# A change to a kernel

A Trainium2 kernel in raw Bass. Each change is traced through the code before it is run; then its result is given, and at the end why.

## The inputs

From the reference program:

~~~python
D_MODEL = 1024
BATCH = 1
SEQ = 2048
DEPTH = 1
DEC_BATCH = 8
DEC_SEQ = 8
PAST_LEN = 2048
PAGE_SIZE = 128
HEAD_DIM = 64
MIX_WIDTH = D_MODEL
A_WIDTH = 3 * MIX_WIDTH // 8
A_HEADS = A_WIDTH // HEAD_DIM
B_WIDTH = 3 * MIX_WIDTH // 8
B_HEADS = B_WIDTH // HEAD_DIM
B_KV_HEADS = B_HEADS // 3
B_KV_WIDTH = B_KV_HEADS * HEAD_DIM
C_WIDTH = MIX_WIDTH - A_WIDTH - B_WIDTH
A_PATTERNS = ((128, 1), (512, 4), (2048, 16))
A_MAX_WINDOW = 2048
B_WINDOW = 128
CONV_WIDTH = 3
FF_DIM = 4 * D_MODEL
NUM_BUCKETS = 32
MAX_DISTANCE = 2048
BLOCK = 128
EPS = 1e-6
SCALE = 1.0 / math.sqrt(HEAD_DIM)
_IN_SIZES = (A_WIDTH, A_WIDTH, A_WIDTH, B_WIDTH, B_KV_WIDTH, B_KV_WIDTH, C_WIDTH, C_WIDTH, C_WIDTH)
IN_WIDTH = sum(_IN_SIZES)
IN_SPLITS = tuple(int(s) for s in np.cumsum(_IN_SIZES)[:-1])
kernel_name = 'hybrid_dilated_swa_conv_decoder_step'
_drawn_inputs = setup_inputs
def setup_inputs(seed: int = 0) -> dict:
    key = jax.random.key(seed)
    ks = jax.random.split(key, 20)
    f32 = jnp.float32
    buf_a = min(A_MAX_WINDOW, PAST_LEN)
    buf_b = min(B_WINDOW, PAST_LEN)
    def nrm(k, shape, s=1.0):
        return s * jax.random.normal(k, shape, f32)
    return {
        'x_prompt': nrm(ks[0], (BATCH, SEQ, D_MODEL)),
        'x_sample': nrm(ks[1], (DEC_BATCH, DEC_SEQ, D_MODEL)),
        'cache_a_k': nrm(ks[2], (DEPTH, DEC_BATCH, buf_a, A_HEADS, HEAD_DIM)),
        'cache_a_v': nrm(ks[3], (DEPTH, DEC_BATCH, buf_a, A_HEADS, HEAD_DIM)),
        'cache_b_k': nrm(ks[4], (DEPTH, DEC_BATCH, buf_b, B_KV_HEADS, HEAD_DIM)),
        'cache_b_v': nrm(ks[5], (DEPTH, DEC_BATCH, buf_b, B_KV_HEADS, HEAD_DIM)),
        'state_conv': nrm(ks[6], (DEPTH, DEC_BATCH, CONV_WIDTH - 1, C_WIDTH)),
        'w_in': nrm(ks[7], (DEPTH, D_MODEL, IN_WIDTH), D_MODEL ** -0.5),
        'w_out': nrm(ks[8], (DEPTH, MIX_WIDTH, D_MODEL), MIX_WIDTH ** -0.5),
        'conv_w': nrm(ks[9], (DEPTH, CONV_WIDTH, C_WIDTH), 0.5),
        'b_sinks': nrm(ks[10], (DEPTH, B_HEADS)),
        'rel_bias': nrm(ks[11], (NUM_BUCKETS, A_HEADS + B_HEADS), 0.5),
        'g_mix_pre': 1.0 + nrm(ks[12], (DEPTH, D_MODEL), 0.1),
        'g_mix_post': 1.0 + nrm(ks[13], (DEPTH, D_MODEL), 0.1),
        'w_up': nrm(ks[14], (DEPTH, D_MODEL, FF_DIM), D_MODEL ** -0.5),
        'w_down': nrm(ks[15], (DEPTH, FF_DIM, D_MODEL), FF_DIM ** -0.5),
        'g_mlp_pre': 1.0 + nrm(ks[16], (DEPTH, D_MODEL), 0.1),
        'g_mlp_post': 1.0 + nrm(ks[17], (DEPTH, D_MODEL), 0.1),
    }
def setup_inputs(seed=0):
    import zlib
    import numpy as np
    out = dict(_drawn_inputs(seed))
    spreads = {}
    factors = {}
    for name, (base, spread) in spreads.items():
        noise = np.random.default_rng([zlib.crc32(name.encode()), seed]).standard_normal(out[name].shape)
        drawn = base * np.exp(spread * noise) if base else spread * noise
        out[name] = __import__('jax').numpy.asarray(drawn.astype(out[name].dtype))
    for name, factor in factors.items():
        out[name] = (out[name] * factor).astype(out[name].dtype)
    return out
~~~

## The kernel

This version passes the check below. Parts that the changes do not touch are left out, as marked.

~~~python
from contextlib import ExitStack
import math
import numpy as np
import concourse.bass as bass
from concourse import mybir
F32 = mybir.dt.float32
F32R = mybir.dt.float32r
ALU = mybir.AluOpType
ACT = mybir.ActivationFunctionType
AX = mybir.AxisListType.X
P = 128
D = 1024
SEQ = 2048
DEC_B, DEC_T = 8, 8
DEC = DEC_B * DEC_T
TOK = SEQ + DEC
TILES = SEQ // P
HD = 64
AH, BH, KVH = 6, 6, 2
AW = AH * HD
BW = BH * HD
KVW = KVH * HD
CW = D - AW - BW
PAST = 2048
BWIN = 128
IN_W = 3 * AW + BW + 2 * KVW + 3 * CW
FBLK = IN_W // P
DBLK = D // P
FF = 4 * D
EPS = 1e-6
SCALE = HD ** -0.5
MASKED = -1e30
BUCKETS = 32
AQ0, AK0, AV0, BQ0, BK0, BV0, CB0, CC0, CX0 = 0, 3, 6, 9, 12, 13, 14, 16, 18
GRP = 352
NGRP = TOK // GRP
assert NGRP * GRP == TOK
def apart(engine):
    engine.nop(nofuse=True)
def f32(ap):
# ... lines 41 to 47 stand in the diff
    def __exit__(self, *exc):
        self.ctx.__exit__(*exc)
        if self.within is None:
            self.nc.clear_and_free_semaphores(self.semaphores)
            self.nc.all_engine_barrier()
    def sb(self, name, shape, dt=F32):
        return self.ctx.enter_context(self.nc.sbuf_tensor(f"{self.name}_{name}", shape, dt))
    def banks(self, name, n):
        return [self.ctx.enter_context(self.nc.psum_tensor(f"{self.name}_{name}{i}", [P, 512], F32)) for i in range(n)]
    def sem(self, name):
        self.semaphores.append(self.nc.alloc_semaphore(f"{self.name}_{name}"))
        return self.semaphores[-1]
# ... lines 60 to 66 stand in the diff
    frm = cache[:, DEC_T * width:].rearrange("b (x n) -> b x n", x=pieces)
    to = out[:, 0:(rows - DEC_T) * width].rearrange("b (x n) -> b x n", x=pieces)
    engine.dma_start(to[b], frm[b]).then_inc(done, 16)
REACH = PAST + 2 * DEC_T
NEAR_COLS = 3 * P
NEAR_FIRST = P - 1
FAR_COLS = 5 * P
FAR_FIRST = P - 1
PART_W = HD + 2
def project(nc, d):
    ORDER = (CC0, CX0, CB0, CC0 + 1, CX0 + 1, CB0 + 1, BK0, BV0, AK0, AK0 + 1, AK0 + 2, AV0, AV0 + 1, AV0 + 2,
             BQ0, BQ0 + 1, BQ0 + 2, AQ0, AQ0 + 1, AQ0 + 2)
    KV_FIRST, KV_BLOCKS = 6, 8
    COLS = ((0, 424), (424, 424), (848, 424), (1272, 424), (1696, 416))
    NG = len(COLS)
    XT = TILES + 1
    X_SLOTS = 8
    SPREAD = 4
    NSPREAD = -(-XT // SPREAD)
    ROWS = 4
    SOURCES = ([("far_exact", c, min(512, REACH - c)) for c in range(0, REACH, 512)] + [("near", 0, NEAR_COLS)] +
               [("far", c, FAR_COLS // 2) for c in (0, FAR_COLS // 2)])
    NCHUNK = len(SOURCES)
    assert sorted(ORDER) == list(range(FBLK)) and COLS[-1][0] + COLS[-1][1] == TOK
    def rows_of(t):
        return DEC if t == TILES else P
    EARLY = 3
    EARLY_TILES = EARLY * SPREAD
    def squared_by_act(t):
        return t % 2 == 0 and t < EARLY_TILES
    def squares_before(t):
        return sum(squared_by_act(y) == squared_by_act(t) for y in range(t))
    ACT_SQUARES = sum(squared_by_act(t) for t in range(XT))
    def spread_chunk(c):
        return (c * SPREAD * P, SPREAD * P) if c < NSPREAD - 1 else (SEQ, DEC)
# ... lines 102 to 124 left out
    with Phase(nc, "pj") as ph:
# ... lines 126 to 208 left out
        block = ph.block()
# ... lines 210 to 236 left out
        @block.sync
# ... lines 238 to 291 left out
        @block.gpsimd
# ... lines 293 to 311 left out
        @block.tensor
# ... lines 313 to 416 left out
        @block.scalar
# ... lines 418 to 513 left out
        @block.vector
        def _(dve):
# ... lines 516 to 530 left out
            def invert(stage, first, last):
                dve.wait_ge(rms_ready, stage + 1)
                nc.vector.reciprocal(rstd[:, first:last], rms[:, first:last]).then_inc(rstd_ready, 1)
                dve.wait_ge(rstd_ready, stage + 1)
                dve.wait_ge(turned_ready, 2 * last)
                for c in range(first // SPREAD, -(-last // SPREAD)):
                    n = spread_chunk(c)[1]
                    m = min(n, P)
                    to = diag[0:m, c * SPREAD * P:c * SPREAD * P + n].rearrange("p (t m) -> p t m", m=m)
                    shape = [m, n // m, m]
                    by = rstd[0:m, c * SPREAD:c * SPREAD + n // m].unsqueeze(2).to_broadcast(shape)
                    nc.vector.tensor_tensor(to, ident[0:m, 0:m].unsqueeze(1).to_broadcast(shape), by, ALU.mult).then_inc(diag_ready, 1)
# ... lines 543 to 567 left out
            def whole(i):
# ... lines 569 to 571 left out
            def convolve(i):
                c = ORDER[i] - CX0
                cc, cx = proj[:, (i - 1) % 2, :], proj[:, i % 2, :]
                whole(i)
# ... lines 576 to 597 left out
            def gate(i):
                c = ORDER[i] - CB0
                whole(i)
                dve.wait_ge(conv_step, 9 * (c + 1))
                nc.vector.tensor_tensor(conv, conv, proj[:, i % 2, :], ALU.mult).then_inc(conv_done, 1)
            for t in range(XT):
# ... lines 604 to 608 left out
                if t == EARLY_TILES:
                    invert(0, 0, EARLY_TILES)
            invert(1, EARLY_TILES, XT)
# ... lines 612 to 638 left out
def attend(nc, d, keep, early):
# ... lines 640 to 651 left out
    JOBS = [(t, "near") if part == 0 else (t, "far") for t in range(len(HEADS))
            for part in range(2 if HEADS[t][0] == "a" else 1)]
    def part_row(j):
        t, what = JOBS[j]
        kind, h = HEADS[t]
        return 2 * AH + h if kind == "b" else (h if what == "near" else AH + h)
    def near_tile(i):
        lo = max(i - 1, 0)
        keys = slice(lo * P, (i + 1) * P)
        return dict(out=i, queries=slice(i * P, (i + 1) * P), keys=keys, n=(i + 1 - lo) * P, values=range(lo, i + 1))
    def far_tile(g, r):
        at = r * GROUPS * P
        return dict(out=4 * g + r, queries=slice(at + g * P, at + (g + 1) * P), keys=slice(at, at + (g + 1) * P), n=(g + 1) * P,
                    values=[4 * b + r for b in range(g + 1)])
    NEAR_UNITS = [[near_tile(2 * i), near_tile(2 * i + 1)] for i in range(TILES // 2)]
    FAR_UNITS = ([[far_tile(0, r) for r in range(4)]] + [[far_tile(1, r), far_tile(1, r + 1)] for r in (0, 2)] +
                 [[far_tile(g, r)] for g in (2, 3) for r in range(4)])
    UNITS = [(j, u) for j in range(len(JOBS)) for u in (NEAR_UNITS if JOBS[j][1] == "near" else FAR_UNITS)]
    NU = len(UNITS)
    assert all(sum(t["n"] for t in u) <= 512 for _, u in UNITS)
    def units_through_job(j):
        return sum(len(NEAR_UNITS if JOBS[x][1] == "near" else FAR_UNITS) for x in range(j + 1))
    def units_through_head(t):
        return units_through_job(max(j for j in range(len(JOBS)) if JOBS[j][0] == t))
    def units_through_set(k):
        return units_through_head(heads_through_set(k) - 1)
    def far_jobs_before(j):
        return sum(JOBS[x][1] == "far" for x in range(j))
    TILES_THROUGH = [sum(len(u) for _, u in UNITS[:n + 1]) for n in range(NU)]
    RAWS = [(what, t) for t in range(len(HEADS)) for what in (("k", "q") if starts_set(t) else ("q",))]
    RAW = 3
    START = 4 * P
    PIECES = [(x, c) for c in (slice(0, START), slice(START, SEQ)) for x in range(2)]
    def splits_through(x):
        return x + 3
# ... lines 687 to 693 stand in the diff
        k_hi = ph.sb("k_hi", [P, 2, SEQ], F32R)
        k_lo = ph.sb("k_lo", [P, 2, SEQ], F32R)
        q2_far = ph.sb("q2_far", [P, SEQ], F32R)
        k_hi_far = ph.sb("k_hi_far", [P, SEQ], F32R)
        k_lo_far = ph.sb("k_lo_far", [P, SEQ], F32R)
        STAGE = STAGES * TILES * (VW + 1)
        stage = early.space("hx", 0, (STAGES, TILES, VW + 1))
        bias_near = early.space("hx", STAGE, (2, 2 * P))
        v_near = [early.space("hx", STAGE + 4 * P, (TILES, VW)), ph.sb("v_near", [P, TILES, VW])]
        v_far = [ph.sb(f"v_far{x}", [P, TILES, VW]) for x in range(2)]
        bias_far = early.space("y", (PROBS + TURNED) * 512, (2, 4 * P))
        first = ph.sb("first", [P, 1 + BH])
        prob = early.space("y", 0, (PROBS, 512))
        p_t = early.space("y", PROBS * 512, (TURNED, 512))
        bias_rows = early.space("part", 0, (PAST + DEC_T,))[0:QH, :]
        score_ps = ph.banks("score", S_BANKS)
        turn_ps = ph.banks("turn", T_BANKS)
        o_ps = ph.banks("o", O_BANKS)
        sink_in = ph.sem("sink_in")
        first_ready = ph.sem("first_ready")
        ones_ready = ph.sem("ones_ready")
        raw_in = ph.sems("raw_in", RAW)
        raw_used = ph.sem("raw_used")
        far_ready = ph.sem("far_ready")
        start_in = ph.sems("start_in", len(PIECES))
        hi_ready = ph.sem("hi_ready")
        near_in = ph.sems("near_in", 2)
        far_in = ph.sems("far_in", 2)
        bias_near_in = ph.sems("bias_near_in", 2)
        bias_far_in = ph.sems("bias_far_in", 2)
        scored = ph.sem("scored")
        biased = ph.sem("biased")
        exped = ph.sem("exped")
        turned = ph.sem("turned")
        t_copied = ph.sem("t_copied")
        weighed = ph.sem("weighed")
        o_copied = ph.sem("o_copied")
        stored = early.stored
        cache_out = ph.sem("cache_out")
        pt_rows = d["pt"].rearrange("f p t -> (f p) t")
        PW = 3 * AH * (VW + 1)
        block = ph.block()
        @block.sync
        def _(sp):
# ... lines 738 to 753 left out
            def load_values(k):
                kind, h = SETS[k]
                if k >= 2:
                    sp.wait_ge(weighed, units_through_set(k - 2))
# ... lines 758 to 776 left out
            def store(j):
                t, what = JOBS[j]
                sp.wait_ge(o_copied, units_through_job(j))
# ... lines 780 to 789 left out
                    load_raw(RAWS.index((what, t)))
            def load_rest(t):
                load_bias(t)
                if starts_set(t):
                    load_values(set_of(t))
            load_raws(0)
            load_bias(0)
            sp.dma_start(ident[:], d["c_ident"]).then_inc(early.ident_in, 16)
            for x in range(2):
                load_raw(x, 1)
            load_values(0)
            load_raws(1)
            load_rest(1)
            load_raws(2)
            for j in range(len(JOBS)):
                t = JOBS[j][0]
                if j and JOBS[j - 1][0] != t:
                    if t + 1 < len(HEADS):
                        load_rest(t + 1)
                    if t + 2 < len(HEADS):
                        load_raws(t + 2)
                if j:
                    store(j - 1)
                    if j == 1:
                        load_decode_masks(sp, d, keep)
                    if 2 <= j < 2 + DEC_T:
                        load_decode_bias(sp, d, keep, bias_rows, j - 2)
                    if j == 2 + DEC_T:
                        load_decode_keys(sp, d, keep, 0)
                    if j == 4 + DEC_T:
                        load_decode_keys(sp, d, keep, 1)
                    if j == len(JOBS) - 2:
                        sp.wait_ge(raw_used, splits_through(len(RAWS) - 1))
                        load_decode_values(sp, d, early.first_values(), 0, keep.v_first_in)
                    if j <= DEC_B:
# ... lines 825 to 831 stand in the diff
        def _(pool):
            for x in range(2):
                nc.gpsimd.memset(v_near[x][:, :, HD:VW], 1.0).then_inc(ones_ready, 1)
                nc.gpsimd.memset(v_far[x][:, :, HD:VW], 1.0).then_inc(ones_ready, 1)
            nc.gpsimd.memset(keep.own[:], 0.0).then_inc(keep.masks_zeroed, 1)
            nc.gpsimd.memset(keep.pick[:], 0.0).then_inc(keep.masks_zeroed, 1)
            def split(x):
                what, t = RAWS[x]
                pool.wait_ge(raw_in[x % RAW], 32 * ((x + 1) // RAW if x % RAW < 2 else x // RAW + 1))
                from_raw = raw[:, x % RAW, :]
                if what == "q":
                    if t >= 2:
                        pool.wait_ge(scored, units_through_head(t - 2))
                    nc.gpsimd.tensor_copy(q2[:, t % 2, :], from_raw).then_inc(hi_ready, 1)
                    pool.wait_ge(hi_ready, splits_through(x))
                    nc.gpsimd.tensor_tensor(q2[HD:P, t % 2, :], raw[HD:P, x % RAW, :], f32(q2[HD:P, t % 2, :]),
                                            ALU.subtract).then_inc(raw_used, 1)
                    pool.wait_ge(raw_used, splits_through(x))
                else:
                    k = set_of(t)
                    if k >= 2:
                        pool.wait_ge(scored, units_through_set(k - 2))
                    nc.gpsimd.tensor_copy(k_hi[:, k % 2, :], from_raw).then_inc(hi_ready, 1)
                    pool.wait_ge(hi_ready, splits_through(x))
                    nc.gpsimd.tensor_tensor(k_lo[:, k % 2, :], from_raw, f32(k_hi[:, k % 2, :]),
                                            ALU.subtract).then_inc(raw_used, 1)
            def regroup(t):
                k = set_of(t)
                j = JOBS.index((t, "far"))
                if t > BH:
                    pool.wait_ge(scored, units_through_job(j - 2))
                for x, (to, frm) in enumerate(((q2_far, q2[:, t % 2, :]), (k_hi_far, k_hi[:, k % 2, :]), (k_lo_far, k_lo[:, k % 2, :]))):
                    if x == 0:
                        pool.wait_ge(raw_used, splits_through(RAWS.index(("q", t))))
                    nc.gpsimd.tensor_copy(to[:, :].rearrange("p (r n) -> p r n", r=RES),
# ... lines 867 to 874 left out
        @block.tensor
        def _(pe):
# ... lines 877 to 893 left out
                for tile in tiles:
                    out = score_ps[n % S_BANKS][:, at:at + tile["n"]]
                    q, hi, lo = ((q2[:, t % 2, :], k_hi[:, k % 2, :], k_lo[:, k % 2, :]) if what == "near" else
                                 (q2_far, k_hi_far, k_lo_far))
                    pe.matmul(out, q[:, tile["queries"]], hi[:, tile["keys"]], start=True, stop=False)
                    last = pe.matmul(out, q[:, tile["queries"]], lo[:, tile["keys"]], start=False, stop=True)
                    at += tile["n"]
                last.then_inc(scored, 1)
            def turn(n):
                tiles = UNITS[n][1]
                if n == 0:
                    pe.wait_ge(early.ident_in, 16)
                pe.wait_ge(exped, n + 1)
                if n >= T_BANKS:
                    pe.wait_ge(t_copied, n - T_BANKS + 1)
                for c in range(0, sum(tile["n"] for tile in tiles), P):
                    last = pe.transpose(turn_ps[n % T_BANKS][:, c:c + P], prob[:, n % PROBS, c:c + P], ident[:])
                last.then_inc(turned, 1)
            def weigh(n):
                j, tiles = UNITS[n]
                t, what = JOBS[j]
                k = set_of(t)
                v = v_near if what == "near" else v_far
                if n == 0 or UNITS[n - 1][0] != j:
                    if what == "near":
                        pe.wait_ge(near_in[k % 2], 16 * (k // 2 + 1))
                    else:
                        pe.wait_ge(far_in[k % 2], 16 * GROUPS * (k // 2 + 1 - KVH // 2))
                pe.wait_ge(t_copied, n + 1)
                if n >= O_BANKS:
                    pe.wait_ge(o_copied, n - O_BANKS + 1)
                c = 0
                for i, tile in enumerate(tiles):
                    for b in tile["values"]:
                        last = pe.matmul(o_ps[n % O_BANKS][:, i * VW:(i + 1) * VW], p_t[:, n % TURNED, c:c + P], v[k % 2][:, b, :],
# ... lines 929 to 934 stand in the diff
                    score(n)
                if 0 <= n - 2 < NU:
                    turn(n - 2)
                if 0 <= n - 3 < NU:
                    weigh(n - 3)
        @block.scalar
        def _(act):
            act.dma_start(first[:, 1:], d["b_sinks"].partition_broadcast(P)).then_inc(sink_in, 16)
            for i, (x, c) in enumerate(PIECES):
                act.wait_ge(start_in[i], 32)
                nc.scalar.copy((k_hi, q2)[x][:, 0, c], raw[:, x, c]).then_inc(hi_ready, 1)
            def exp(n):
                j, tiles = UNITS[n]
                act.wait_ge(biased, TILES_THROUGH[n])
                at = 0
                for tile in tiles:
                    row = prob[:, n % PROBS, at:at + tile["n"]]
                    last = nc.scalar.activation(row, row, ACT.Exp, bias=stage[:, j % STAGES, tile["out"], VW:VW + 1], scale=-1.0)
                    at += tile["n"]
                last.then_inc(exped, 1)
            def copy_turned(n):
                c = sum(tile["n"] for tile in UNITS[n][1])
                act.wait_ge(turned, n + 1)
                if n >= TURNED:
                    act.wait_ge(weighed, n - TURNED + 1)
                nc.scalar.copy(p_t[:, n % TURNED, 0:c], turn_ps[n % T_BANKS][:, 0:c]).then_inc(t_copied, 1)
            for n in range(NU + 2):
                if 0 <= n - 1 < NU:
                    exp(n - 1)
                if 0 <= n - 2 < NU:
                    copy_turned(n - 2)
        @block.vector
        def _(dve):
            nc.vector.memset(first[:, 0:1], -MASKED).then_inc(first_ready, 1)
            dve.wait_ge(sink_in, 16)
# ... lines 970 to 1004 left out
            def copy_out(n):
                j, tiles = UNITS[n]
                o = tiles[0]["out"]
                dve.wait_ge(weighed, n + 1)
                m = len(tiles)
                nc.vector.tensor_copy(stage[:, j % STAGES, o:o + m, 0:VW],
                                      o_ps[n % O_BANKS][:, 0:m * VW].rearrange("p (m e) -> p m e", e=VW)).then_inc(o_copied, 1)
            for n in range(NU + 4):
                if 0 <= n - 4 < NU:
                    copy_out(n - 4)
                if n < NU:
# ... lines 1016 to 1024 left out
class MergeInputs:
    def __init__(self, ph):
        self.phase = ph
# ... lines 1028 to 1133 left out
def out_and_mlp(nc, d, early):
# ... lines 1135 to 1197 left out
    UNITS = [step for step in STEPS if step[0] in ("op", "up", "down")]
    NU = len(UNITS)
# ... lines 1200 to 1225 left out
    def merge_at(step, phase):
# ... lines 1227 to 1229 left out
        for half in range(2):
            if i == 3 * half + phase:
# ... lines 1232 to 1251 left out
    with Phase(nc, "ml", early.phase) as ph:
# ... lines 1253 to 1300 left out
        cache_out = ph.sem("cache_out")
# ... lines 1302 to 1308 left out
        block = ph.block()
# ... lines 1310 to 1349 left out
                frm = d["x1"][row:row + m, :]
            engine.dma_start(res[0:m, u % 2, :], frm).then_inc(res_in[u % 2], 16)
        def store_y(engine, g, j):
            t0, m = tiles(g)[j]
            row = SPANS[g][0] + t0
            engine.wait_ge(res_used, RES.index(("x1", g, j)) + 1)
            engine.dma_start(y_s if row == SEQ else y_p[row:row + m, :], y[0:m, j, :]).then_inc(y_out, 16)
        @block.sync
        def _(sp):
            def load_raw(n):
                kind, g, part, i = UNITS[n]
                if n // 2 >= RAW:
                    sp.wait_ge(w_lo_ready, n + 2 - 2 * RAW)
                at, landed = raw[:, n // 2 % RAW, :], raw_in[n // 2 % RAW]
                if kind == "up":
                    sp.dma_start(at.rearrange("p (k m) -> p k m", m=2 * P), up_v[(part * PF + i) // 2]).then_inc(landed, 16)
                    return
                half, k = divmod(i, PD)
                cols = slice(half * HALF, (half + 1) * HALF)
                frm = out_v[k // 2] if kind == "op" else down_v[(part * PD + k) // 2]
                sp.dma_start(at.rearrange("p (k c) -> p k c", c=HALF), frm[:, :, cols]).then_inc(landed, 16)
            load_part(sp, d, early, MERGED_EARLY)
            load_part(sp, d, early, MERGED_EARLY + 1)
            load_convs(sp, 1)
            for n in range(2 * RAW, NU, 2):
                load_raw(n)
                if n == 8:
                    sp.dma_start(gain_post[:], d["g_mix_post"].partition_broadcast(P)).then_inc(gain_in, 16)
                    sp.dma_start(gain_pre[:], d["g_mlp_pre"].partition_broadcast(P)).then_inc(gain_in, 16)
                if n == 16:
                    sp.dma_start(gain[:], d["g_mlp_post"].partition_broadcast(P)).then_inc(const_in, 16)
            for j in CLOSING_ORDER[0:2]:
                load_res(sp, "x1", NG - 1, j)
            for place, j in enumerate(CLOSING_ORDER):
                store_y(sp, NG - 1, j)
# ... lines 1385 to 1390 stand in the diff
                if t >= 2 * PROMPT_TILES:
                    pool.wait_ge(filled, turns_through(("h", t // PROMPT_TILES - 1, 0, t % PROMPT_TILES)))
                merge_combine(pool, nc, early, t)
            def add_residual(what, g, j):
                u, m = RES.index((what, g, j)), tiles(g)[j][1]
                at = (mixed(g) if what == "x" else y)[0:m, j, :]
                pool.wait_ge(scaled, u + 1)
                pool.wait_ge(res_in[u % 2], 16 * (u // 2 + 1))
                nc.gpsimd.tensor_tensor(at, at, res[0:m, u % 2, :], ALU.add).then_inc(res_used, 1)
            def split_lo(n):
                pool.wait_ge(w_hi_ready, n + 1)
                nc.gpsimd.tensor_tensor(split_of(w_lo, n), raw_of(n), f32(split_of(w_hi, n)),
                                        ALU.subtract).then_inc(w_lo_ready, 1)
            def low(step):
                kind, g, part, i = step
                for c, (c0, m) in enumerate(chunks(g)):
                    z = FIRST_Z[step] + c
                    pool.wait_ge(a_hi_done, z + 1)
                    prompt = min(m, GT - DEC - c0)
                    last = nc.gpsimd.tensor_tensor(a_lo[:, i, c0:c0 + prompt], a[:, z % 2, 0:prompt],
                                                   f32(a_hi[:, i, c0:c0 + prompt]), ALU.subtract)
                    if prompt < m:
                        last = nc.gpsimd.tensor_tensor(a_hi[:, i, GT:], a[:, z % 2, prompt:m],
                                                       f32(a_hi[:, i, c0 + prompt:c0 + m]), ALU.subtract)
                    last.then_inc(a_lo_done, 1)
            for n in range(AHEAD):
                split_lo(n)
            for n in range(NU):
                step = UNITS[n]
                if n + AHEAD < NU:
                    split_lo(n + AHEAD)
                if step[0] == "up":
                    low(step)
                if step in CHAIN and CHAIN[step][1] < len(tiles(CHAIN[step][0])):
                    add_residual("x", *CHAIN[step])
# ... lines 1426 to 1433 left out
                if merge_at(step, 4) is not None:
                    combine(merge_at(step, 4))
                if merge_at(step, 0) is not None:
                    merge_difference(pool, nc, early, merge_at(step, 0))
                if merge_at(step, 2) is not None:
                    merge_denominators(pool, nc, early, merge_at(step, 2))
        @block.tensor
        def _(pe):
# ... lines 1442 to 1499 left out
            def down_tile(n, j):
# ... lines 1501 to 1509 left out
                for b in range(DF):
# ... lines 1511 to 1519 left out
                    for p, w in ((act_hi, hi), (act_hi, lo), (act_lo, hi)):
                        last = pe.matmul(out, p[:, f, t0:t0 + m], w[:, b, :], start=(f == 0 and p is act_hi and w is hi),
                                         stop=(f == PF - 1 and p is act_lo))
                if k0 == PD - 1:
                    last.then_inc(y_done, 1)
                elif n < NU - CLOSING and j == len(tiles(g)) - 1:
                    last.then_inc(down_used, 1)
            def products_by_tile():
                first, second, third = range(NU - CLOSING, NU)
# ... lines 1529 to 1542 left out
            for step in STEPS:
# ... lines 1544 to 1550 left out
                elif step[0] in ("op", "down"):
                    if n < NU - CLOSING:
# ... lines 1553 to 1555 left out
        @block.scalar
        def _(act):
# ... lines 1558 to 1643 left out
            for step in STEPS:
# ... lines 1645 to 1651 left out
                else:
                    if n + AHEAD < NU:
# ... lines 1654 to 1666 left out
                    if merge_at(step, 1) is not None:
# ... lines 1668 to 1680 left out
                    if kind == "up" and i == 3:
                        b = g * PARTS + part
                        cache, out = ((d["cache_a_k"], d["o_a_k_s"]), (d["cache_a_v"], d["o_a_v_s"]))[b // DEC_B]
                        copy_cache(act, cache, out, b % DEC_B, 160, cache_out)
# ... lines 1685 to 1688 left out
            act.wait_ge(cache_out, 16 * DEC_B * 2)
        @block.vector
        def _(dve):
# ... lines 1692 to 1805 left out
            for step in STEPS:
# ... lines 1807 to 1813 left out
                else:
# ... lines 1815 to 1825 left out
                    if merge_at(step, 0) is not None:
# ... lines 1827 to 1831 left out
                    if merge_at(step, 3) is not None:
# ... lines 1833 to 1884 left out
def load_decode_bias(sp, d, keep, bias_rows, q):
    rows = slice(q * AH, (q + 1) * AH)
    near = AH * NEAR_COLS + 2 * P - 1 - BWIN - q
    sp.dma_start(bias_rows[rows, :], bass.AP(d["source"].tensor, DEC_T - 1 - q, [[REACH, AH], [1, PAST + DEC_T]])).then_inc(keep.const_in, 16)
    sp.dma_start(keep.bias[rows, A_KEYS:A_KEYS + DEC_T],
                 bass.AP(d["source_near"].tensor, near + BWIN, [[NEAR_COLS, BH], [1, DEC_T]])).then_inc(keep.const_in, 16)
    sp.dma_start(keep.bias[rows, A_KEYS + DEC_T:],
                 bass.AP(d["source_near"].tensor, near, [[NEAR_COLS, BH], [1, BWIN]])).then_inc(keep.const_in, 16)
    sp.dma_start(keep.sink[rows, :], d["b_sinks"].rearrange("l h -> h l")).then_inc(keep.const_in, 16)
def place_decode_bias(dve, nc, keep, bias_rows):
    dve.wait_ge(keep.const_in, 16 * CONST_LOADS)
    far = bias_rows[:, 0:PAST - NEAR].rearrange("p (g r) -> p g r", r=16)[:, :, 0:DEC_T]
    nc.vector.tensor_scalar(keep.minus_sink[:], keep.sink[:], -1.0, None, ALU.mult).then_inc(keep.bias_ready, 1)
    nc.vector.tensor_copy(keep.bias[LEFT, 0:FAR_T * P].rearrange("p (g r) -> p g r", r=DEC_T), far).then_inc(keep.bias_ready, 1)
    nc.vector.tensor_copy(keep.bias[LEFT, FAR_T * P:A_KEYS], bias_rows[:, PAST - NEAR:]).then_inc(keep.bias_ready, 1)
    dve.wait_ge(keep.bias_ready, 3)
    nc.vector.tensor_copy(keep.bias[RIGHT, 512:A_KEYS], keep.bias[LEFT, 512:A_KEYS]).then_inc(keep.bias_ready, 1)
def load_decode_keys(sp, d, keep, b):
    s = b % 2
    flat = d["cache_a_k"].rearrange("l b t h e -> (l b) t (h e)")[b]
    new = d["kv"][SEQ:, :].rearrange("(b t) c -> b t c", t=DEC_T)[b]
    for t in range(FAR_T):
        far = flat[t * 2 * P:(t + 1) * 2 * P, :].rearrange("(g r) c -> g r c", r=16)[:, 0:DEC_T, :]
        sp.dma_start(keep.k[:, s, t, :], far).then_inc(keep.k_in[s], 16)
    sp.dma_start(keep.k[:, s, FAR_T:, :], flat[PAST - NEAR:, :].rearrange("(t p) c -> p t c", p=P)).then_inc(keep.k_in[s], 16)
    sp.dma_start(keep.kb[:, s, :], d["cache_b_k"].rearrange("l b t h e -> (l b) t (h e)")[b]).then_inc(keep.k_in[s], 16)
    sp.dma_start(keep.k_new[:, s, 0:AW], new[:, 0:AW]).then_inc(keep.k_in[s], 16)
    sp.dma_start(keep.k_new[:, s, AW:], new[:, 2 * AW:2 * AW + KVW]).then_inc(keep.k_in[s], 16)
def decode(nc, d, keep, early):
    QUADS = [range(0, 4), range(4, 8), range(8, KT)]
    TURNS = [(0, 0), (1, 0), (0, 1), (1, 1), (0, 2), (1, 2), (3, 0), (2, 0), (2, 1), (2, 2)]
    NX = len(TURNS)
    CHUNKS = 4
    CHUNK_COLS = ((0, 512), (512, 512), (1024, A_KEYS - 1024), (A_KEYS, B_KEYS))
    CHUNK_SIDE = (LEFT, RIGHT, RIGHT, LEFT)
    CHUNK_BANK = (0, 0, 1, 1)
# ... lines 1921 to 1927 stand in the diff
        v_new = ph.sb("v_new", [P, 2, AW + KVW])
        k_t = ph.sb("k_t", [P, KEYS, 512])
        prob = ph.sb("prob", [QH, 2, A_KEYS + B_KEYS + 1])
        low = ph.sb("low", [QH, 2, CHUNKS])
        least = ph.sb("least", [QH, 2])
        total = ph.sb("total", [P, 2, 2])
        inverse = ph.sb("inverse", [P, 2])
        picked_by = ph.sb("picked_by", [P, 2, DEC_T])
        p_t = ph.sb("p_t", [P, KT + 2, SIDE])
        o = ph.sb("o", [P, 2, AH * HD])
        rows = [ph.sb("rows", [DEC_T, AW + BW]), early.hx[0:DEC_T, PROMPT_TILES, 0:AW + BW]]
        kt_ps = ph.banks("kt", TURNED)
        s_ps = ph.banks("s", 2)
        pt_ps = ph.banks("pt", 1)[0]
        o_ps = ph.banks("o", 1)[0]
        misc_ps = ph.banks("misc", 1)[0]
        zeroed = ph.sem("zeroed")
        q_zeroed = ph.sem("q_zeroed")
        q_placed = ph.sem("q_placed")
        v_in = ph.sems("v_in", 2)
        v_new_in = ph.sems("v_new_in", 2)
        kt_ready = ph.sem("kt_ready")
        kt_copied = ph.sem("kt_copied")
        scored = ph.sem("scored")
        biased = ph.sem("biased")
        least_ready = ph.sem("least_ready")
        sink_placed = ph.sem("sink_placed")
        exped = ph.sem("exped")
        pt_ready = ph.sem("pt_ready")
        pt_copied = ph.sem("pt_copied")
        weighed = ph.sem("weighed")
        norm_step = ph.sem("norm_step")
        o_masked = ph.sem("o_masked")
        picked = ph.sem("picked")
        rows_copied = ph.sem("rows_copied")
        rows_out = [ph.sem("rows_out"), early.rows_out]
        ZEROED = 4
        NORM = 4
        block = ph.block()
        def turn_cols(x):
            return CHUNK_COLS[TURNS[x][0]][1]
        def merged_at(x):
            return {0: (0, 1), 1: (2,), 2: (3,), 3: (4,), 4: (5,)}.get(x, ())
        @block.sync
        def _(sp):
            def load_keys(b):
                if b >= 2:
                    sp.wait_ge(kt_ready, NX * (b - 1))
                load_decode_keys(sp, d, keep, b)
            for b in range(2, DEC_B):
                load_keys(b)
                if b == 2:
                    for done, stores in zip(early.stored, early.stores):
                        sp.wait_ge(done, 16 * stores)
                for t in merged_at(b - 2):
                    load_part(sp, d, early, t)
            sp.wait_ge(weighed, 2)
            for n in range(0, 2 * RAW_SLOTS, 2):
                load_out_weights(sp, d, early, n)
            for j in range(PROMPT_TILES):
# ... lines 1988 to 1993 stand in the diff
            nc.gpsimd.memset(total[:], 1.0).then_inc(zeroed, 1)
            def load_values(b):
                s = b % 2
                new = d["kv"][SEQ:, :].rearrange("(b t) c -> b t c", t=DEC_T)[b]
                if b >= 3:
                    pool.wait_ge(weighed, 2 * (b - 1))
                if b:
                    load_decode_values(pool, d, v[:, s, :], b, v_in[s])
                if b == 2:
                    pool.wait_ge(weighed, 2)
                pool.dma_start(v_new[0:DEC_T, s, 0:AW], new[:, AW:2 * AW]).then_inc(v_new_in[s], 16)
                pool.dma_start(v_new[DEC_T:2 * DEC_T, s, AW:], new[:, 2 * AW + KVW:]).then_inc(v_new_in[s], 16)
            pool.wait_ge(zeroed, ZEROED)
            for b in range(DEC_B + 2):
                if b < DEC_B:
                    load_values(b)
                for t in merged_at(b - 5):
                    merge_combine(pool, nc, early, t)
                for t in merged_at(b - 4):
                    merge_denominators(pool, nc, early, t)
                for t in merged_at(b - 3):
                    merge_difference(pool, nc, early, t)
        @block.tensor
        def _(pe):
            def turn_keys(b, x):
                s, n = b % 2, NX * b + x
                if x == 0:
                    pe.wait_ge(keep.k_in[s], 16 * KEY_LOADS * (b // 2 + 1))
                if n >= TURNED:
                    pe.wait_ge(kt_copied, n - TURNED + 1)
                out = kt_ps[n % TURNED]
                chunk, pair = TURNS[x]
                if chunk == 3:
                    pe.transpose(out[:, 0:DEC_T], keep.k_new[:, s, AW:], ident[0:DEC_T, 0:DEC_T])
                    last = pe.transpose(out[:, DEC_T:B_KEYS], keep.kb[:, s, :], ident[:])
# ... lines 2029 to 2061 left out
            def weigh(b):
# ... lines 2063 to 2079 left out
                pe.matmul(o_ps[left, a], p_t[:, TILE_NEW, :], v_new[:, s, a], start=False, stop=True).then_inc(weighed, 1)
                pe.matmul(o_ps[right, kv], p_t[:, TILE_NEW, :], v_new[:, s, kv], start=True, stop=False)
                pe.matmul(o_ps[right, kv], p_t[:, TILE_B, :], values[:, KT * AW:], start=False, stop=True).then_inc(weighed, 1)
# ... lines 2083 to 2106 left out
        @block.scalar
        def _(act):
# ... lines 2109 to 2128 left out
            def copy_probs(b):
                act.wait_ge(pt_ready, 2 * b + 1)
                if b:
                    act.wait_ge(weighed, 2 * b)
# ... lines 2133 to 2159 left out
        @block.vector
        def _(dve):
# ... lines 2162 to 2180 left out
                start = keep.minus_sink[:, 0:1] if i == 3 else -MASKED
                nc.vector.tensor_tensor_reduce(prob[:, s, c0:c0 + m], s_ps[CHUNK_BANK[i]][side, 0:m], keep.bias[side, c0:c0 + m], -1.0,
                                               start, ALU.add, ALU.min, low[:, s, i:i + 1]).then_inc(biased, 1)
            def lowest(b):
                dve.wait_ge(biased, CHUNKS * b + 4)
                nc.vector.tensor_reduce(least[:, b % 2:b % 2 + 1], low[:, b % 2, 0:3], AX, ALU.min).then_inc(least_ready, 1)
            def invert(b):
                s, at = b % 2, NORM * b
                dve.wait_ge(exped, 2 * (b + 1))
                nc.vector.tensor_copy(total[RIGHT, s, :], total[LEFT, s, :]).then_inc(norm_step, 1)
                dve.wait_ge(norm_step, at + 1)
                nc.vector.reciprocal(inverse[BOTH, :], total[BOTH, s, :]).then_inc(norm_step, 1)
                dve.wait_ge(norm_step, at + 2)
                if b:
                    dve.wait_ge(picked, 2 * b)
                for i in range(2):
                    nc.vector.tensor_scalar(picked_by[BOTH, i, :], keep.pick[BOTH, :], inverse[BOTH, i:i + 1], None, ALU.mult).then_inc(norm_step, 1)
            def mask(b):
                if b:
                    dve.wait_ge(picked, 2 * b)
                dve.wait_ge(weighed, 2 * (b + 1))
                nc.vector.tensor_tensor(o[BOTH, 0, :], o_ps[BOTH, 0:AW], keep.own[BOTH, :, :].rearrange("p h e -> p (h e)"), ALU.mult).then_inc(o_masked, 1)
                heads = o[RIGHT, 1, :].rearrange("p (h e) -> p h e", h=BH)
                for kv in range(KVH):
                    src = o_ps[RIGHT, AW + kv * HD:AW + (kv + 1) * HD].unsqueeze(1).to_broadcast([QH, 3, HD])
                    nc.vector.tensor_tensor(heads[:, 3 * kv:3 * kv + 3, :], src, keep.own[RIGHT, 3 * kv:3 * kv + 3, :], ALU.mult).then_inc(o_masked, 1)
            place_queries()
            for c in range(DEC_B + 1):
                if c >= 2:
                    mask(c - 2)
                    invert(c - 2)
                if c < DEC_B:
                    for i in (0, 1, 3, 2):
                        add_bias(c, i)
                    lowest(c)
                for t in merged_at(c - 4):
# ... lines 2217 to 2224 stand in the diff
    own[scores, scores % AH] = 1.0
    pick = np.zeros((DEC_T * AH, DEC_T), np.float32)
    pick[scores, scores // AH] = 1.0
    scale = np.ones((P, FBLK), np.float32)
    scale[:, AQ0:AK0] = scale[:, BQ0:BK0] = SCALE
    return {"c_ident": np.eye(P, dtype=np.float32), "c_scale": scale, "c_own": own, "c_pick": pick,
            "c_bucket_a": bucket_rows(PAST + DEC_T - 1 - np.arange(REACH), a_counts),
            "c_bucket_near": bucket_rows(2 * P - 1 - np.arange(NEAR_COLS), b_counts),
            "c_bucket_far": bucket_rows(4 * (4 * P - 1 - np.arange(FAR_COLS)), far_counts)}
SCRATCH = {
    "pt": (FBLK, P, TOK),
    "kv": (TOK, D),
    "oct": (2, P, TOK),
    "source": (AH, REACH),
    "source_near": (AH + BH, NEAR_COLS),
    "source_far": (AH, FAR_COLS),
    "spread_near": (AH + BH, P, NEAR_COLS),
    "spread_far": (AH, P, FAR_COLS),
    "part": (SEQ, 2 * AH + BH, PART_W),
    "mix": (DEC, AW + BW),
    "x1": (TOK, D),
}
def build(nc, tensors):
    scratch = {name: nc.dram_tensor(f"scratch_{name}", shape, F32).ap() for name, shape in SCRATCH.items()}
    d = {**tensors, **scratch}
    project(nc, d)
    em = Phase(nc, "em")
    with em:
        early = MergeInputs(em)
        with Phase(nc, "dk", em) as ph:
            keep = DecodeInputs(ph)
            attend(nc, d, keep, early)
            decode(nc, d, keep, early)
        out_and_mlp(nc, d, early)
_INS = ["x_prompt", "x_sample", "cache_a_k", "cache_a_v", "cache_b_k", "cache_b_v", "state_conv", "w_in", "w_out",
# ... lines 2260 to 2280 left out
~~~

## The check

Each version is built for the chip and then run in the instruction-level simulator with its race detector on. The run must end, and the outputs must be finite and agree with the reference within bounds. A version can fail by a data race, a semaphore race, a deadlock, NaN or inf, wrong values, a read of memory that it has not written, or a refusal by the build. The simulator fills memory that was never written with NaN and refuses most reads of bytes that still belong to an earlier tile.

## Change 1, to the kernel above

~~~diff
--- before.py
+++ after.py
@@ -41,7 +41,7 @@
     return ap.bitcast(F32)
 class Phase:
     def __init__(self, nc, name, within=None):
-        self.nc, self.name, self.ctx, self.within = nc, name, ExitStack(), within
+        self.nc, self.name, self.ctx, self.within, self.whole = nc, name, ExitStack(), within, None
         self.semaphores = within.semaphores if within else []
     def __enter__(self):
         return self
@@ -60,7 +60,11 @@
     def sems(self, name, n):
         return [self.sem(f"{name}{i}") for i in range(n)]
     def block(self):
-        return self.ctx.enter_context(self.nc.Block())
+        if self.within is not None:
+            return self.within.block()
+        if self.whole is None:
+            self.whole = self.ctx.enter_context(self.nc.Block())
+        return self.whole
 def copy_cache(engine, cache, out, b, pieces, done):
     rows, width = cache.shape[2], cache.shape[3] * cache.shape[4]
     cache, out = (a.rearrange("l b t h e -> (l b) (t h e)") for a in (cache, out))
@@ -687,7 +691,7 @@
     S_BANKS, T_BANKS, O_BANKS = 3, 3, 2
     PROBS, TURNED = 4, 3
     STAGES = 3
-    with Phase(nc, "at") as ph:
+    with Phase(nc, "at", early.phase) as ph:
         ident = early.ident
         raw = early.raw
         q2 = ph.sb("q2", [P, 2, SEQ], F32R)
@@ -825,7 +829,7 @@
                         copy_cache(sp, d["cache_b_k"], d["o_b_k_s"], j - 1, 16, cache_out)
                         copy_cache(sp, d["cache_b_v"], d["o_b_v_s"], j - 1, 16, cache_out)
             store(len(JOBS) - 1)
-            sp.wait_ge(cache_out, 16 * DEC_B * 2)
+            early.caches_out = cache_out
             for s in range(STAGES):
                 early.stores[s] = sum(1 if JOBS[j][1] == "near" else GROUPS for j in range(s, len(JOBS), STAGES))
         @block.gpsimd
@@ -929,6 +933,7 @@
                                          start=(b == tile["values"][0]), stop=(b == tile["values"][-1]))
                         c += P
                 last.then_inc(weighed, 1)
+            early.weighed, early.o_copied, early.units = weighed, o_copied, NU
             pe.wait_ge(ones_ready, 4)
             for n in range(NU + 3):
                 if n < NU:
@@ -1385,6 +1390,7 @@
                 if place + 2 < MT:
                     load_res(sp, "x1", NG - 1, CLOSING_ORDER[place + 2])
             sp.wait_ge(y_out, 16 * tile_of(NG, 0))
+            sp.wait_ge(early.caches_out, 16 * DEC_B * 2)
         @block.gpsimd
         def _(pool):
             def combine(t):
@@ -1921,7 +1927,7 @@
     SCORED_AT = (5, 6, 10, 7)
     KEYS, TURNED = 6, 3
     TILE_B, TILE_NEW = KT, KT + 1
-    with Phase(nc, "de") as ph:
+    with Phase(nc, "de", early.phase) as ph:
         ident = early.ident
         q_all = ph.sb("q_all", [P, DEC_B, 4, DEC_T, AH])
         v = ph.sb("v", [P, 2, V_COLS])
@@ -1988,6 +1994,7 @@
                 load_conv(sp, d, early, 0, j, j * P, P)
         @block.gpsimd
         def _(pool):
+            pool.wait_ge(early.weighed, early.units)
             nc.gpsimd.memset(v_new[:], 0.0).then_inc(zeroed, 1)
             nc.gpsimd.memset(p_t[:], 0.0).then_inc(zeroed, 1)
             nc.gpsimd.memset(o[:], 0.0).then_inc(zeroed, 1)
@@ -2217,8 +2224,8 @@
                     merge_invert(dve, nc, early, t)
                 for t in merged_at(c - 2):
                     merge_lowest(dve, nc, early, t)
+            invert(DEC_B - 1)
             mask(DEC_B - 1)
-            invert(DEC_B - 1)
 def constants():
     scores = np.arange(DEC_T * AH)
     own = np.zeros((DEC_T * AH, AH, HD), np.float32)
~~~

### Trace

1. The diff, hunk by hunk.
 - `Phase` gains `self.whole`, initially `None`.
 - `block()` of a nested phase forwards to `within.block()`. The outermost phase enters one `nc.Block()` and returns it again.
 - `at` and `de` become children of `early.phase`. Their `__exit__` no longer clears semaphores or runs `all_engine_barrier()`.
 - SP in `attend` drops the `cache_out` wait and stores the semaphore as `early.caches_out`.
 - PE in `attend` publishes `early.weighed`, `early.o_copied` and `early.units = NU`.
 - SP in `out_and_mlp` waits `early.caches_out` for `16 * DEC_B * 2` at its end.
 - Pool in `decode` waits `early.weighed` for NU before its memsets.
 - The final `mask(7)` and `invert(7)` swap places.

2. Block nesting. `project` builds `pj` with no parent, so it has its own block, clear and barrier. `em` has no parent. The first nested call, in `at`, reaches `em.block()` and enters the block in `em.ctx`; `de` and `ml` receive the same object. Each engine then runs attend, decode and MLP in program order with no barrier. Whether a block takes several functions per engine is builder behaviour that is not printed. `early.weighed` is assigned in attend's PE function, which stands before decode's pool function.

3. Semaphores. Children append to `within.semaphores`, cleared once by `em`. Attend allocates: three single ones, 3 `raw_in`, 2, 4 `start_in`, `hi_ready`, 8 in pairs, 7 unit counters, `cache_out`: 29. Decode adds about 27. The rest is partly unseen. Prefixes `at_`, `de_`, `ml_` keep names apart, so `weighed` in decode is another semaphore and starts from its own zero.

4. Cache copies. The loop issues two copies for each j = 1..8: 16 DMAs, 256 in all. The moved wait asks 16*8*2 = 256. These copies are DRAM to DRAM into outputs, and no later printed reader uses them. The delayed wait covers them.

5. SBUF reuse by Pool. Decode's `v_new`, `p_t`, `o`, `total` and `v` take addresses freed by attend. Pool's last attend work, `regroup`, ends long before PE stops reading, so would a memset trample operands? `pool.wait_ge(early.weighed, early.units)` needs all NU units. Each unit increments once by its last matmul, and matmuls complete in order, as the Trainium skill states under TensorE. NU units weighed imply `t_copied`, `turned`, `exped`, `biased`, `scored` for all. `v` DMAs follow `zeroed`. Ordered.

6. SBUF reuse by DVE. Its attend loop ends with `copy_out(NU-1)`, preceded by `dve.wait_ge(weighed, n + 1)` with n+1 = NU. Thus `q_all` and `prob` writes come after every attend read of those bytes.

7. SBUF reuse by ACT. Its last attend wait is weaker: `weighed` at NU-3. Units NU-2 and NU-1 may still read `p_t` or `v_far`. Could ACT write there? Attend's order per partition is: q2 16384, k_hi to 32768, k_lo to 49152, q2_far to 57344, k_hi_far to 65536, k_lo_far to 73728, then the values. Decode's order is q_all 6144 B, v, v_new, k_t, prob. From the chunk structure with ten tiles, v ends near 37888, v_new 41984, k_t 54272, prob 65672. These lie on score operands. ACT has seen all `biased`, hence all `scored`. Key copies also follow `kt_ready`, which PE raises after its final attend matmuls. The opening ACT lines are left out, but writes to `prob` or `k_t` would be ordered.

8. PSUM. Attend has score 0-2, turn 3-5, o 6-7; decode has kt 0-2, s 3-4, pt 5, o 6, misc 7. PE's `turn_keys(0, 0)` has n = 0 and no bank wait. Is `score_ps[0]` still read by DVE? PE has already waited `t_copied` NU, which follows `exped` and `biased` for all units, so banks 0-2 are free; the same wait frees 3-5. For banks 6-7 the readers are `copy_out(NU-2)` and `copy_out(NU-1)`, and `early.o_copied` is never waited on. Decode's `weigh(0)` needs probabilities, which need `biased` from decode's DVE `add_bias(0, ...)`. VectorE is strict FIFO with those copies ahead, so the chain orders the write. Misc is first written after `exped`, which follows decode's `biased`, so the same chain orders it.

9. Early regions. SP's `load_part` in decode comes after `sp.wait_ge(done, 16 * stores)` for all stages. Those stores follow `o_copied`, so `stage` and the scratch `part` rows are settled. `bias_rows` lies in the same part region. The call of `place_decode_bias` is left out, so its exact place cannot be checked. `rows[1]` in `hx` is first written for b=1, well after attend's last `weigh`.

10. The swap. `invert(7)` waits `exped` 16, `norm_step` 29 and 30, `picked` 14; none comes from `mask(7)`. `mask(7)` waits `picked` 14 and `weighed` 16. Picks of b=6 depend on `mask(6)` and `invert(6)`, already issued. Counts on `norm_step` and `o_masked` are unchanged, so there is neither a cycle nor an altered value.

11. Decode to MLP. MLP buffers cover `dk` and `de` space. Printed SP work starts with `load_part` and `load_convs`. Later `load_raw` waits on `w_lo_ready`, and the gain loads stand behind it. Pool's `split_lo` waits `w_hi_ready`, which ACT would raise after its last decode work. The remaining exposure is PE writing bank 7 while ACT copies the last rows from misc, and early DVE writes over `rows` or `picked_by`. The MLP opening lines of PE, DVE and ACT are left out, so no conflict is shown.

12. Weighing. Every printed boundary closes. The riskiest new accesses are Pool's memsets over attend's operands, closed by the wait on `early.weighed`, and PE's reuse of bank 6, closed through DVE order and `biased`. The remaining danger is a data race at the unseen MLP start. The forecast is a pass with moderate confidence.

Verdict before the run: it passes the check (chance of passing: 62 in 100).

### Result

The version passed the check. It also gave the right result on a Trainium2 chip.

## Why change 1 passed

A near version failed with a data race:

~~~text
RaceCondition: Single-core race (core 0)
WRITE(de_v_new) without proper synchronization with prior op READ(at_k_lo) which is PE instruction #4251, but this WRITE is only synchronized with PE instructions through #4241.
Prior Instruction I-6766 :  PE Matmult out=[dt.float32@at_score2_set:[[512, 128], [1, 128]]] in=[dt.float32r@at_k_lo_set+2048:[[4096, 128], [1, 128]], dt.float32r@at_q2_set+2048:[[4096, 128], [1, 128]]] start_tensor_calc=False stop_tensor_calc=True tile_size=(128, 128) tile_position=(0, 0) 
Current Instruction I-9115 :  PL Memset out=[dt.float32@de_v_new_set:[[1024, 128], [1, 1024]]] mode=Const constant=0  update:S[de_zeroed]++1
~~~

From that version to this one:

~~~diff
--- before.py
+++ after.py
@@ -830,4 +830,5 @@
                         copy_cache(sp, d["cache_b_v"], d["o_b_v_s"], j - 1, 16, cache_out)
             store(len(JOBS) - 1)
+            early.caches_out = cache_out
             for s in range(STAGES):
                 early.stores[s] = sum(1 if JOBS[j][1] == "near" else GROUPS for j in range(s, len(JOBS), STAGES))
@@ -933,4 +934,5 @@
                         c += P
                 last.then_inc(weighed, 1)
+            early.weighed, early.o_copied, early.units = weighed, o_copied, NU
             pe.wait_ge(ones_ready, 4)
             for n in range(NU + 3):
@@ -1389,4 +1391,5 @@
                     load_res(sp, "x1", NG - 1, CLOSING_ORDER[place + 2])
             sp.wait_ge(y_out, 16 * tile_of(NG, 0))
+            sp.wait_ge(early.caches_out, 16 * DEC_B * 2)
         @block.gpsimd
         def _(pool):
@@ -1992,4 +1995,5 @@
         @block.gpsimd
         def _(pool):
+            pool.wait_ge(early.weighed, early.units)
             nc.gpsimd.memset(v_new[:], 0.0).then_inc(zeroed, 1)
             nc.gpsimd.memset(p_t[:], 0.0).then_inc(zeroed, 1)
~~~

The change makes `at` and `de` children of `early.phase`, so their `__exit__` no longer reaches `all_engine_barrier()`. That barrier, and the end of the block that each phase had to itself, had kept decode's first writes behind attend's last reads. The weakest place is Pool: its last attend work is a regroup, while PE still scores and weighs the final units.

`pool.wait_ge(early.weighed, early.units)` now stands before the first memset. NU units weighed means that every score, turn and weigh matmul has finished: the Trainium skill's TensorE page says matmuls complete in program order, and `weigh(n)` is issued after `score(n)`.

The near version lacked that wait and the line publishing `early.weighed`. Its message pairs the memset of `de_v_new` (I-9115) with the PE read of `at_k_lo` (I-6766, the `start=False, stop=True` score matmul). Pool was ordered only through PE #4241, and the read was #4251.

The deciding rule comes from code and message: once freed SBUF bytes are reused without a barrier, each engine's first compute write to them needs a wait, or for its own earlier work an explicit drain where that covers it, behind their last readers and writers. DVE has its own in `copy_out`, `dve.wait_ge(weighed, n + 1)`, which reaches NU. ACT has `act.wait_ge(biased, TILES_THROUGH[n])`, which covers the score operands.

The trace in hindsight. Step 5 decided it, naming the wait and the operands it protects; the near run confirms that hazard. Step 3 is false in "Decode adds about 27": the printed declarations give 22 new semaphores (3, 4 in two pairs, 14 single counters, 1 new `rows_out`); 29 for attend is right. The other numbers recount: 256 cache increments, `norm_step` 29 and 30, `exped` 16, `picked` 14. The byte places in step 7 rest on unprinted `V_COLS` and `A_KEYS`, though the message does place `de_v_new` over `at_k_lo`. The `rows[1]` remark in step 9, the misc bank in step 8 and step 11 beyond its SP and Pool lines rest on left-out lines. The passes in simulator and on the chip settle the shared block's legality and show no failure at the MLP boundary; they do not display its ordering lines.

To carry over. When nested phases lose their closing barrier but still reuse freed SBUF, check for every engine that its first compute write to those bytes follows a wait, or for its own earlier work an explicit drain where that covers it, behind their last readers and writers, especially on an engine such as Pool whose own work ended early.
